# A change to a kernel

A Trainium2 kernel in Tile. Each change is traced through the code before it is run; then its result is given, and at the end why.

## The inputs

From the reference program:

~~~python
D_MODEL = 1024
BATCH = 1
SEQ = 1024
DEPTH = 2
GRID_W = 64
CTX_LEN = 256
HEAD_DIM = 64
ROPE_THETA = 10000.0
EPS = 1e-6
ATTN_SCALE = HEAD_DIM ** -0.5
Q_BLOCK = 128
ATT_WIDTH = D_MODEL // 2
ATT_HEADS = ATT_WIDTH // HEAD_DIM
ATT_KV_HEADS = ATT_HEADS // 4
ATT_GROUP = ATT_HEADS // ATT_KV_HEADS
ATT_KV_WIDTH = ATT_KV_HEADS * HEAD_DIM
POOL_WINDOWS = (2, 4, 8, 16)
POOL_WIDTH = D_MODEL // 4
POOL_GROUP_DIM = POOL_WIDTH // len(POOL_WINDOWS)
NA_WIDTH = D_MODEL // 4
NA_HEADS = NA_WIDTH // HEAD_DIM
NA_KH_MAX = 8
NA_KW = 16
MIX_WIDTH = ATT_WIDTH + POOL_WIDTH + NA_WIDTH
IN_SPLITS = (ATT_WIDTH, ATT_KV_WIDTH, ATT_KV_WIDTH, ATT_WIDTH,
             POOL_WIDTH, POOL_WIDTH,
             NA_WIDTH, NA_WIDTH, NA_WIDTH, NA_WIDTH)
IN_OFFSETS = tuple(int(o) for o in np.cumsum((0,) + IN_SPLITS))
IN_WIDTH = IN_OFFSETS[-1]
SPLIT_POINTS = IN_OFFSETS[1:-1]
kernel_name = "hybrid_parallel_heads_diffusion_block"
_drawn_inputs = setup_inputs
def setup_inputs(seed: int = 0) -> dict:
    key = jax.random.key(seed)
    ks = jax.random.split(key, 16)
    f32 = jnp.float32
    n = lambda k, shape: jax.random.normal(k, shape, f32)
    return {
        "x": n(ks[0], (BATCH, SEQ, D_MODEL)),
        "c": n(ks[1], (BATCH, D_MODEL)),
        "ctx": n(ks[2], (BATCH, CTX_LEN, D_MODEL)),
        "c_ctx": n(ks[3], (D_MODEL,)),
        "norm_gain": 1.0 + 0.02 * n(ks[4], (DEPTH, D_MODEL)),
        "w_mod": 0.5 * D_MODEL ** -0.5 * n(ks[5], (DEPTH, D_MODEL, 3 * D_MODEL)),
        "b_mod": 0.02 * n(ks[6], (DEPTH, 3 * D_MODEL)),
        "w_in": D_MODEL ** -0.5 * n(ks[7], (DEPTH, D_MODEL, IN_WIDTH)),
        "att_q_gain": 1.0 + 0.02 * n(ks[8], (DEPTH, HEAD_DIM)),
        "att_k_gain": 1.0 + 0.02 * n(ks[9], (DEPTH, HEAD_DIM)),
        "pool_w": POOL_GROUP_DIM ** -0.5 * n(ks[10], (DEPTH, len(POOL_WINDOWS), POOL_GROUP_DIM, POOL_GROUP_DIM)),
        "pool_scale": 1.0 + 0.02 * n(ks[11], (DEPTH, POOL_WIDTH)),
        "na_q_gain": 1.0 + 0.02 * n(ks[12], (DEPTH, HEAD_DIM)),
        "na_k_gain": 1.0 + 0.02 * n(ks[13], (DEPTH, HEAD_DIM)),
        "na_rpb": 0.1 * n(ks[14], (DEPTH, NA_HEADS, 2 * NA_KH_MAX - 1, 2 * NA_KW - 1)),
        "w_out": MIX_WIDTH ** -0.5 * n(ks[15], (DEPTH, MIX_WIDTH, D_MODEL)),
    }
def setup_inputs(seed=0):
    import zlib
    import numpy as np
    out = dict(_drawn_inputs(seed))
    spreads = {}
    factors = {'ctx': 5.203,
     'norm_gain': 8.0,
     'b_mod': 4.77,
     'att_q_gain': 8.0,
     'att_k_gain': 8.0,
     'pool_scale': 8.0,
     'na_q_gain': 8.0,
     'na_k_gain': 8.0,
     'na_rpb': 28.187}
    for name, (base, spread) in spreads.items():
        noise = np.random.default_rng([zlib.crc32(name.encode()), seed]).standard_normal(out[name].shape)
        drawn = base * np.exp(spread * noise) if base else spread * noise
        out[name] = __import__('jax').numpy.asarray(drawn.astype(out[name].dtype))
    for name, factor in factors.items():
        out[name] = (out[name] * factor).astype(out[name].dtype)
    return out
~~~

## The kernel

This version passes the check below. Parts that the changes do not touch are left out, as marked.

~~~python
from contextlib import ExitStack
import concourse.bass as bass
import concourse.tile as tile
from concourse import mybir
from concourse._compat import with_exitstack
F32 = mybir.dt.float32
F32R = mybir.dt.float32r
BF16 = mybir.dt.bfloat16
AF = mybir.ActivationFunctionType
ALU = mybir.AluOpType
AX = mybir.AxisListType
PSUM = bass.MemoryType.PSUM
DRAM = bass.MemoryType.DRAM
P = 128
D = 1024
SEQ = 1024
CTX = 256
NT = SEQ + CTX
DEPTH = 2
KT = D // P
NTL = SEQ // P
NTT = NT // P
HD = 64
EPS = 1e-6
NEG = -1e30
PB = 7
QB = 6
GA_AHEAD = 8
C_AQ, C_AK, C_AG, C_BZ, C_NQ, C_NV, C_NG = 0, 512, 768, 1280, 1792, 2304, 2560
POOL_W = (2, 4, 8, 16)
RPB_PAD = 64
RPB_H = 15 * 31
RPB_S = 2 * RPB_PAD + DEPTH * 4 * RPB_H
def na_keys(j):
    if j < 2:
        return 0, 4, 6 - 2 * j
    if j < 6:
        return j - 2, 5, None
    return 4, 4, 14 - 2 * j
class _Env:
    pass
class _Lag:
    def __init__(self):
        self.q = []
    def later(self, k, fn):
        self.q.append((k, fn))
    def tick(self):
        due = [fn for k, fn in self.q if k <= 0]
        self.q = [(k - 1, fn) for k, fn in self.q if k > 0]
        for fn in due:
            fn()
    def flush(self):
        while self.q:
            self.tick()
@with_exitstack
def hybrid_block_kernel(
    ctx: ExitStack,
    tc: tile.TileContext,
    x, c, ctx_in, c_ctx, norm_gain, w_mod, b_mod, w_in, att_q_gain, att_k_gain,
    pool_w, pool_scale, na_q_gain, na_k_gain, na_rpb, w_out,
    k_ident, k_cos, k_sin, k_mask, k_edge, k_sel,
    out,
):
    nc = tc.nc
    PE, ACT, DVE, POOL, SP = nc.tensor, nc.scalar, nc.vector, nc.gpsimd, nc.sync
    def pool(name, bufs=1, space=None, side=None):
        kw = {}
        if space is not None:
            kw["space"] = space
        if space is not DRAM:
            kw["reuse_waits"] = "tile"
        if side is not None:
            kw["side"] = side
        return tc.tile_pool(name=name, bufs=bufs, **kw)
    ACT.preload_act_table_set("natural_log_exp_and_others")
    ctx.enter_context(tc.manual_schedule(engines={mybir.EngineType.PE}))
    dram = ctx.enter_context(pool("dram", 1, DRAM))
    const = ctx.enter_context(pool("const"))
    small = ctx.enter_context(pool("small", 4))
    pss = ctx.enter_context(pool("pss", 1, PSUM))
    ps_b = [pss.tile([P, 512], F32, name=f"ps_b{i}") for i in range(3)]
    ps_c = pss.tile([P, 512], F32, name="ps_c")
    wide = _Env()
    wide.n, wide.b = 0, 0
    wide.px = ctx.enter_context(ExitStack())
    def use_banks(kind):
        wide.px.close()
        wp_ = wide.px.enter_context(pool(f"psw{wide.b}_{wide.n}", 1, PSUM))
        n, w = (4, 512) if kind == "one" else (2, 1024)
        wide.t = [wp_.tile([P, w], F32, name=f"ps_w{i}") for i in range(n)]
    def ps_wide(name):
        wide.n += 1
        return wide.t[wide.n % len(wide.t)]
    ps_pair = ps_bank = ps_wide
    def ps_one(name):
        wide.b += 1
        return ps_b[wide.b % 3]
    def ps_acc(name):
        return ps_c
    def dt_(shape, name, dt=F32):
        return dram.tile(shape, dt, name=name)
    modd = [dt_([2, 3 * D], f"modd{l}") for l in range(DEPTH)]
    rpbd = dt_([64, RPB_S], "rpbd")
    xs = dt_([NTT, P, D], "xs")
    qad = dt_([4, 2, P, NT], "qad")
    kad = dt_([1, 2, P, NT], "kad")
    qnd = dt_([2, 2, P, NT], "qnd")
    knd = dt_([2, 2, P, NT], "knd")
    agd = dt_([4, P, SEQ], "agd")
    agc = dt_([2, P, 512], "agc")
    ngd = dt_([NTT, P, 256], "ngd")
    upd = dt_([2, P, NT], "upd")
    ident = const.tile([P, P], F32, name="ident")
    SP.dma_start(out=ident, in_=k_ident)
    ones = const.tile([P, 64], F32, name="ones")
    DVE.memset(ones, 1.0)
    onec = const.tile([P, 1], F32, name="onec")
    DVE.memset(onec, 1.0)
    cmask = const.tile([P, 64], F32, name="cmask")
    SP.dma_start(out=cmask, in_=k_mask)
    edge = const.tile([P, 2, 16], F32, name="edge")
    gcol = const.tile([P, 4, DEPTH], F32, name="gcol")
    def load_gains():
        for i, g in enumerate((na_k_gain, att_k_gain, att_q_gain, na_q_gain)):
            for hf in range(2):
                SP.dma_start(out=gcol[hf * 64:(hf + 1) * 64, i, :], in_=g.rearrange("l d -> d l"))
        DVE.tensor_scalar(out=gcol[:, 2:4], in0=gcol[:, 2:4], scalar1=0.125, scalar2=None, op0=ALU.mult)
    hh = const.tile([P, KT, NT], F32R, name="hh")
    hl = const.tile([P, KT, NT], F32R, name="hl")
    cvec = const.tile([P, KT, 2], F32, name="cvec")
    acol = const.tile([P, DEPTH, 2, KT], F32, name="acol")
    bcol = const.tile([P, DEPTH, 2, KT], F32, name="bcol")
    nbcol = const.tile([P, DEPTH, 2, KT], F32, name="nbcol")
    def rsqrt(v, n, tag):
        t = small.tile([P, n], F32, tag=tag + "t", name="rs_t")
        y = small.tile([P, n], F32, tag=tag + "y", name="rs_y")
        a = small.tile([P, n], F32, tag=tag + "a", name="rs_a")
        ACT.activation(out=t, in_=v, func=AF.Ln)
        ACT.activation(out=y, in_=t, func=AF.Exp, scale=-0.5)
        DVE.tensor_tensor(out=a, in0=y, in1=y, op=ALU.mult)
        DVE.scalar_tensor_tensor(out=a, in0=a, scalar=-0.5, in1=v, op0=ALU.mult, op1=ALU.mult)
        DVE.scalar_tensor_tensor(out=y, in0=a, scalar=1.5, in1=y, op0=ALU.add, op1=ALU.mult)
        return y
    def sigmoid(dst, src):
        ACT.activation(out=dst, in_=src, func=AF.Exp, scale=-1.0)
        ACT.activation(out=dst, in_=dst, func=AF.Ln, bias=onec)
        ACT.activation(out=dst, in_=dst, func=AF.Exp, scale=-1.0)
    def mod_part(l, c0, wpool, wbufs):
        st = _Env()
        def step(k):
            if k == 0:
                st.b = wpool.tile([P, 256], F32, name="bmod")
# ... lines 153 to 156 left out
            t = wpool.tile([P, D], F32, name="wmod", bufs=wbufs)
# ... lines 158 to 161 left out
            if k == KT - 1:
                m = wpool.tile([P, 256], F32, name="msb")
                for n in range(4):
                    r = slice(32 * n, 32 * n + 2)
                    DVE.tensor_tensor(out=m[r], in0=st.ps[r, 0:256], in1=st.b[r], op=ALU.add)
                    SP.dma_start(out=modd[l][:, c0 + n * 256:c0 + (n + 1) * 256], in_=m[r])
        return [lambda k=k: step(k) for k in range(KT)]
    def mod_cols(l):
        g = small.tile([P, KT], F32, tag="gcol", name="gcol")
        SP.dma_start(out=g, in_=norm_gain[l].rearrange("(k p) -> p k", p=P))
        for v in range(2):
            SP.dma_start(out=bcol[:, l, v, :], in_=modd[l][v, 0:D].rearrange("(k p) -> p k", p=P))
            s = small.tile([P, KT], F32, tag="scol", name="scol")
            SP.dma_start(out=s, in_=modd[l][v, D:2 * D].rearrange("(k p) -> p k", p=P))
            DVE.scalar_tensor_tensor(out=acol[:, l, v, :], in0=s, scalar=1.0, in1=g, op0=ALU.add, op1=ALU.mult)
            DVE.tensor_scalar(out=nbcol[:, l, v, :], in0=bcol[:, l, v, :], scalar1=-1.0, scalar2=None, op0=ALU.mult)
    def rows3(t):
        return t.rearrange("p (k c) -> p k c", c=P)
    def h_norm(n, hp=None):
        ss = small.tile([P, 4], F32, tag="lnss", name="lnss")
        xts, outs = [], []
        def add(xt):
            o = rows3(hp.tile([P, D], F32, name="xn", bufs=4)) if hp else hl[:, :, NTL * P:(NTL + 1) * P]
            i = len(xts)
            xts.append(xt)
            outs.append(o if hp else xt)
            ACT.activation(out=o, in_=xt, func=AF.Square, accum_out=ss[:, i:i + 1])
        def done():
            vv = small.tile([P, 4], F32, tag="lnv", name="lnv")
            DVE.tensor_scalar(out=vv[:, :n], in0=ss[:, :n], scalar1=1.0 / D, scalar2=EPS, op0=ALU.mult, op1=ALU.add)
            y = rsqrt(vv[:, :n], n, "ln")
            for i, xt in enumerate(xts):
                DVE.tensor_scalar(out=outs[i], in0=xt, scalar1=y[:, i:i + 1], scalar2=None, op0=ALU.mult)
            return outs
        return add, done
    def h_norm_all(xts):
        add, done = h_norm(len(xts))
        for xt in xts:
            add(xt)
        return done()
    def h_steps(l, t0, xns, hp, tname="htmp"):
# ... lines 203 to 205 left out
        def step(k):
            ps = ps_one("ps_ht")
            for i in range(n):
                PE.transpose(ps[:, i * P:(i + 1) * P], xns[i][:, k, :], ident)
            a, b, nb = acol[:, l, v, k:k + 1], bcol[:, l, v, k:k + 1], nbcol[:, l, v, k:k + 1]
            dst = hh[:, k, t0 * P:t0 * P + w]
            ACT.activation(out=dst, in_=ps[:, :w], func=AF.Identity, scale=a, bias=b)
            tmp = hp.tile([P, 512], F32, name=tname, bufs=2)
            POOL.tensor_scalar(out=tmp[:, :w], in0=dst.bitcast(F32), scalar1=1.0, scalar2=nb, op0=ALU.mult, op1=ALU.add)
            DVE.scalar_tensor_tensor(out=hl[:, k, t0 * P:t0 * P + w], in0=ps[:, :w], scalar=a, in1=tmp[:, :w],
                                     op0=ALU.mult, op1=ALU.subtract)
        return [lambda k=k: step(k) for k in range(KT)]
    def x_rows(t):
        return x[0, t * P:(t + 1) * P, :] if t < NTL else ctx_in[0, (t - NTL) * P:(t - NTL + 1) * P, :]
    def split_w(pair, raw, cols):
        ACT.activation(out=pair[0][:, cols], in_=raw, func=AF.Copy)
        DVE.tensor_tensor(out=pair[1][:, cols], in0=raw, in1=pair[0][:, cols].bitcast(F32), op=ALU.subtract)
    CHUNKS = ((0, 4), (4, 4), (8, 2))
# ... lines 224 to 230 left out
    def load_x(t0, n, tiles):
        for i, xt in enumerate(tiles):
            SP.dma_start(out=xt, in_=rows3(x_rows(t0 + i)))
        return tiles
    x0 = load_x(0, 4, [rows3(pm.tile([P, D], F32, name="xt", bufs=8)) for _ in range(4)])
    vrow = pm.tile([40, P], F32, name="vrow")
# ... lines 237 to 239 left out
    sel = pm.tile([P, 2], F32, name="sel")
    SP.dma_start(out=sel, in_=k_sel)
    def mod_load(j):
        blk = stg.tile([P, KT, 256], F32, name="wmod", bufs=4)
        for i in range(2):
            SP.dma_start(out=blk[:, :, i * P:(i + 1) * P],
                         in_=w_mod[0, :, i * D + j * P:i * D + (j + 1) * P].rearrange("(k p) c -> p k c", p=P))
        return blk
    def mod_rows(blk):
        ps = ps_acc("ps_mod")
        for k in range(KT):
            g = k % 4 * 32
            PE.matmul(ps[g:g + 32, 0:256], csel[:, k, :], blk[:, k, :], start=(k < 4), stop=(k >= 4))
        m = pm.tile([P, 256], F32, name="mrows", bufs=2)
        ACT.activation(out=m, in_=ps[:, 0:256], func=AF.Copy)
        return m
    def mod_set(j, m):
        ps = ps_one("ps_sel")
        for i in range(2):
            PE.matmul(ps[:, 2 * i:2 * i + 2], m[:, i * P:(i + 1) * P], sel, start=True, stop=True)
        DVE.tensor_scalar(out=acol[:, 0, :, j], in0=ps[:, 2:4], scalar1=vcol[:, 32 + j:33 + j], scalar2=vcol[:, 16 + j:17 + j],
                          op0=ALU.add, op1=ALU.mult)
        DVE.tensor_scalar(out=bcol[:, 0, :, j], in0=ps[:, 0:2], scalar1=vcol[:, 24 + j:25 + j], scalar2=None, op0=ALU.add)
        DVE.tensor_scalar(out=nbcol[:, 0, :, j], in0=bcol[:, 0, :, j], scalar1=-1.0, scalar2=None, op0=ALU.mult)
    blocks = [mod_load(0)]
    ps = ps_one("ps_v")
    PE.transpose(ps[:, 0:40], vrow, ident[0:40, 0:40])
    vcol = pm.tile([P, 40], F32, name="vcol")
    DVE.tensor_copy(vcol, ps[:, 0:40])
    DVE.tensor_scalar(out=vcol[:, 32:40], in0=vcol[:, 32:40], scalar1=1.0, scalar2=None, op0=ALU.add)
    csig = pm.tile([P, 16], F32, name="csig")
# ... lines 271 to 273 left out
    csel = pm.tile([P, KT, 32], F32, name="csel")
# ... lines 275 to 277 left out
    def emit_bias(kz):
        z = kz.tile([64, RPB_PAD], F32, name="rpbz")
        DVE.memset(z, 0.0)
        SP.dma_start(out=rpbd[:, 0:RPB_PAD], in_=z)
        SP.dma_start(out=rpbd[:, RPB_S - RPB_PAD:], in_=z)
        SP.dma_start(out=rpbd[:, RPB_PAD:RPB_S - RPB_PAD],
                     in_=na_rpb.rearrange("l h a b -> (l h a b)").unsqueeze(0).to_broadcast([64, DEPTH * 4 * RPB_H]))
    def head(src, h, kind, cols):
        return src[h // 2, kind, h % 2 * 64:(h % 2 + 1) * 64, cols]
    def load_parts(t, src, h, cols, top=0):
        for kind in range(2):
            i = kind ^ top
            SP.dma_start(out=t[i * 64:(i + 1) * 64].bitcast(F32), in_=head(src, h, kind, cols))
    for l in range(DEPTH):
# ... lines 292 to 302 left out
        def fill(n=1):
            for _ in range(n):
                if todo:
                    todo.pop(0)()
        def load_w_tile(cols, k):
            wh = wp.tile([P, 512], F32R, name="wh", bufs=9)
            wl = wp.tile([P, 512], F32R, name="wl", bufs=9)
            raw = wp.tile([P, 512], F32, name="wraw", bufs=4)
            o = 0
            for c0, w in cols:
                SP.dma_start(out=raw[:, o:o + w], in_=w_in[l, k * P:(k + 1) * P, c0:c0 + w])
                o += w
            split_w((wh, wl), raw[:, :o], slice(0, o))
            return wh, wl
        def load_w(cols):
            return [load_w_tile(cols, k) for k in range(KT)]
        def proj_tok(W, t, n, off=0):
            ps = ps_bank("ps_tok")
            ts_ = slice(t * P, (t + 1) * P)
            for k in range(KT):
                wh, wl = W[k]
                a, b = hh[:, k, ts_], hl[:, k, ts_]
                PE.matmul(ps[:, :n], a, wh[:, off:off + n], start=(k == 0), stop=False)
                PE.matmul(ps[:, :n], a, wl[:, off:off + n], start=False, stop=False)
                PE.matmul(ps[:, :n], b, wh[:, off:off + n], start=False, stop=(k == KT - 1))
            return ps
        def feat_step(ps, W, k, f, t0, n):
            wh, wl = W[k]
            fs, ts_ = slice(f * P, (f + 1) * P), slice(t0, t0 + n)
            PE.matmul(ps[:, :n], wh[:, fs], hh[:, k, ts_], start=(k == 0), stop=False)
            PE.matmul(ps[:, :n], wh[:, fs], hl[:, k, ts_], start=False, stop=False)
            PE.matmul(ps[:, :n], wl[:, fs], hh[:, k, ts_], start=False, stop=(k == KT - 1))
        def proj_feat(W, f, t0, n, bank=None):
            ps = (bank or ps_bank)("ps_feat")
            for k in range(KT):
                feat_step(ps, W, k, f, t0, n)
            return ps
        def silu_to(dst, ps, n, s=None):
            s = s or wp.tile([P, 512], F32, name="sig", bufs=2)
            sigmoid(s[:, :n], ps)
            DVE.tensor_tensor(out=dst, in0=ps, in1=s[:, :n], op=ALU.mult)
        ntok = SEQ if last else NT
        L = ntok + (24 if last else 32)
        streams = [(0, 8, SEQ)] + ([] if last else [(SEQ, 24 + SEQ, CTX)])
        def pool_mix(f):
            z = zt[:, f]
            sa = pb.tile([P, NT + 32], F32, name="sa", tag="sa")
            sb = pb.tile([P, NT + 32], F32, name="sb", tag="sb")
            pl = pb.tile([P, NT], F32, name="pl")
# ... lines 352 to 366 left out
        def pool_out(f, pl):
            wbd = pb.tile([P, P], F32, name="wbd", bufs=2)
# ... lines 369 to 371 left out
            psc = pb.tile([P, 1], F32, name="psc", bufs=2)
            SP.dma_start(out=psc, in_=pool_scale[l, f * P:(f + 1) * P].unsqueeze(1))
            for t0, n in chunks:
                ps = ps_one("ps_pb")
                PE.matmul(ps[:, :n], wbd, pl[:, t0:t0 + n], start=True, stop=True)
                DVE.scalar_tensor_tensor(out=ub[:, f, t0:t0 + n], in0=ps[:, :n], scalar=psc, in1=ub[:, f, t0:t0 + n],
                                         op0=ALU.mult, op1=ALU.mult)
                SP.dma_start(out=upd[f, :, t0:t0 + n], in_=ub[:, f, t0:t0 + n])
        def pool_in(f, t0, n, ps):
            if f < 2:
                o = t0 + (8 if t0 < SEQ else 24)
                ACT.activation(out=zt[:, f, o:o + n], in_=ps[:, :n], func=AF.Copy)
            else:
                silu_to(ub[:, f - 2, t0:t0 + n], ps[:, :n], n)
        if l:
            W = early_w + [load_w_tile([(C_BZ, 512)], k) for k in range(2, KT)]
# ... lines 388 to 403 left out
        else:
            W = []
            banks = [ps_bank("ps_feat") for _ in range(4)]
            rows = None
            x1 = [rows3(pm.tile([P, D], F32, name="xt", bufs=8)) for _ in range(4)]
            for j in range(KT + 4):
# ... lines 410 to 425 left out
                if j == KT:
                    SP.dma_start(out=edge, in_=k_edge)
                    x2 = load_x(NTL, 2, [rows3(pm.tile([P, D], F32, name="xt", bufs=8)) for _ in range(2)])
# ... lines 429 to 439 left out
        if l:
            av = lp.tile([P, NTT, 128], F32, name="av")
        nv = lp.tile([P, NTT, 256], F32, name="nv")
        if not l:
            av = lp.tile([P, NTT, 128], F32, name="av")
# ... lines 445 to 447 left out
        zt = pb.tile([P, 2, NT + 32], F32, name="zt")
        ub = pb.tile([P, 2, NT], F32, name="ub")
        DVE.memset(zt[:, :, 0:8], 0.0)
        DVE.memset(zt[:, :, 8 + SEQ:24 + SEQ], 0.0)
        if not last:
            DVE.memset(zt[:, :, 24 + NT:32 + NT], 0.0)
        for f in range(2):
            pool_in(f, 0, 512, banks[f])
# ... lines 456 to 458 left out
        for t0, n in chunks[1:2]:
            for f in range(4):
                pool_in(f, t0, n, proj_feat(W, f, t0, n, ps_one if l or f == 3 else None))
                fill(3)
        for t0, n in chunks[2:]:
# ... lines 464 to 471 left out
        if l == 0:
# ... lines 473 to 475 left out
            for c0 in (0, D, 2 * D):
                todo += mod_part(1, c0, modp, 2)
            todo.append(lambda: mod_cols(1))
        pb = pbx.enter_context(pool(f"pc{l}", side=left))
        if l == 0:
            emit_bias(pb)
        pl = pool_mix(0)
        W = load_w([(C_NG, 256)])
        if l == 0:
            load_gains()
        for t in range(ntq):
            ps = proj_tok(W, t, 256)
            g = wp.tile([P, 512], F32, name="gate", bufs=2)
# ... lines 489 to 496 left out
        W = load_w([(C_AK, 256), (C_NV, 256)])
        ipx = ExitStack()
        def open_ip():
            env.ip = ipx.enter_context(pool(f"ip{l}", side=left))
            ip = env.ip
            cs, sn = [ip.tile([P, NTL, 64], F32, name=n) for n in ("cos", "sin")]
# ... lines 503 to 505 left out
            for nm, gain in (("k", att_k_gain), ("q", att_q_gain)):
                g = ip.tile([P, 64], F32, name="g" + nm)
# ... lines 508 to 510 left out
                ct = ip.tile([P, NTL, 64], F32, name="ct" + nm)
                st = ip.tile([P, NTL, 64], F32, name="st" + nm)
# ... lines 513 to 522 left out
        def qk_norm(ps, nh, t, rope):
            ip = env.ip
            w = nh * 64
            sq = ip.tile([P, 512], F32, name="sq", bufs=2)
            ACT.activation(out=sq[:, :w], in_=ps, func=AF.Square)
            ss = small.tile([P, 8], F32, tag="qss", name="qss")
            DVE.reduce_sum(out=ss[:, :nh], in_=sq[:, :w].rearrange("p (h d) -> p h d", d=64), axis=AX.X)
            v = small.tile([P, 8], F32, tag="qv", name="qv")
            DVE.tensor_scalar(out=v[:, :nh], in0=ss[:, :nh], scalar1=1.0 / HD, scalar2=EPS, op0=ALU.mult, op1=ALU.add)
            y = rsqrt(v[:, :nh], nh, "qk")
            xn = ip.tile([P, 512], F32, name="qkn", bufs=3)
# ... lines 534 to 539 left out
            r = ip.tile([P, 512], F32, name="qkr", bufs=3)
            r2 = ip.tile([P, 512], F32, name="qkr2", bufs=1)
# ... lines 542 to 553 left out
        def qk_store(xr, np_, t, gain, dst):
            ps = ps_one("ps_qk").rearrange("p (a b) -> p a b", a=4)
            for i in range(np_):
                PE.transpose(ps[:, i, :], xr[:, i * P:(i + 1) * P], ident)
            hi = env.ip.tile([P, 4, P], F32R, name="qkhi", bufs=3)
            lo = env.ip.tile([P, 4, P], F32R, name="qklo", bufs=3)
# ... lines 560 to 570 left out
        for t in list(range(NTL, NTT)) + list(range(NTL)):
# ... lines 572 to 576 left out
            fill()
            lag.later(2, lambda xr=xr, t=t, lat=lat: qk_store(xr, 1, t, None if lat else env.gc["ak"], kad))
            lag.tick()
        W = load_w([(C_AQ, 512)])
        for t in range(ntq):
# ... lines 582 to 584 left out
            fill()
            lag.later(2, lambda xr=xr, t=t, lat=lat: qk_store(xr, 4, t, None if lat else env.gc["aq"], qad))
            lag.tick()
        W = load_w([(C_NQ, 512)])
        for t in range(NTT):
            if t < ntq:
                ps = proj_tok(W, t, 512)
                xr = qk_norm(ps, 8, t, None)
                lag.later(2, lambda xr=xr, t=t: qk_store(xr, 2, t, env.gc["nq"], qnd))
                lag.later(2, lambda xr=xr, t=t: qk_store(xr[:, 256:512], 2, t, env.gc["nk"], knd))
                fill()
            else:
                ps = proj_tok(W, t, 256, 256)
                xr = qk_norm(ps[:, 0:256], 4, t, None)
                lag.later(2, lambda xr=xr, t=t: qk_store(xr, 2, t, env.gc["nk"], knd))
            lag.tick()
        W = load_w([(C_AG, 512)])
        gates = []
        def gate_tok(t):
            ps = proj_tok(W, t, 512)
            g = wp.tile([P, 512], F32, name="gate", bufs=2)
            silu_to(g, ps, 512)
            SP.dma_start(out=agc[t - NTL], in_=g)
        def gate_out(ps, f, t0, n, s=None):
            g = s or wp.tile([P, 512], F32, name="gate", bufs=2)
            silu_to(g, ps, 512, s)
            SP.dma_start(out=agd[f, :, t0:t0 + n], in_=g)
        def gate_feat(f, t0, n):
            gate_out(proj_feat(W, f, t0, n, ps_one if f == 3 else None), f, t0, n)
        gates = [lambda t=t: gate_tok(t) for t in range(NTL, ntq)]
        gates += [lambda f=f, t0=t0, n=n: gate_feat(f, t0, n) for f in range(4) for t0, n in chunks[:2]]
        for g in gates[:2]:
            g()
# ... lines 618 to 622 left out
        akx, attx = ExitStack(), ExitStack()
        ak_ = akx.enter_context(pool(f"attk{l}", side=left))
        tab_bufs = [(ak_.tile([P, 14, 64], F32, name=f"ntab{i}"), ak_.tile([P, 10, 64], F32, name=f"itab{i}")) for i in range(2)]
        def kst():
            return ak_.tile([P, NT], F32R, name="kst", bufs=6)
        def load_high(src, h):
            k1 = kst()
            for i in range(2):
                SP.dma_start(out=k1[i * 64:(i + 1) * 64].bitcast(F32), in_=head(src, h, 1, slice(0, NT)))
            return k1
        def load_gk(g):
            k1, k2 = load_high(kad, g), kst()
            SP.dma_start(out=k2[64:128].bitcast(F32), in_=head(kad, g, 0, slice(0, NT)))
            POOL.memset(k2[0:64].bitcast(F32), 0.0)
            POOL.memset(k2[0:1].bitcast(F32), 1.0)
            return k1, k2
        def na_table(h):
            T, I = tab_bufs[h % 2]
            for qr in range(2):
                off = RPB_PAD + (l * 4 + h) * RPB_H + (1 - qr) * 31 + 15
                SP.dma_start(out=T[qr * 64:(qr + 1) * 64],
                             in_=bass.AP(rpbd.tensor, rpbd.offset + off, [[RPB_S - 1, 64], [31, 14], [1, 64]]))
            DVE.tensor_tensor(out=T, in0=T, in1=cmask.unsqueeze(1).to_broadcast([P, 14, 64]), op=ALU.add)
        def na_inner(h):
            T, I = tab_bufs[h % 2]
            ACT.activation(out=I, in_=T[:, 2:12], func=AF.Copy)
            POOL.memset(I[0:64, 8:10], NEG)
            POOL.memset(I[64:128, 0:1], NEG)
            POOL.memset(I[64:128, 9:10], NEG)
        def load_nq(h, c0, n):
            t = ak_.tile([P, 512], F32R, name="nq", tag="q", bufs=QB)
            load_parts(t[:, :n], qnd, h, slice(c0, c0 + n), 1 - h % 2)
            return t
        cur = {}
        def na_keys_load(pr):
            heads = (2 * pr, 2 * pr + 1)
            k1 = [load_high(knd, h) for h in heads]
            k2 = kst()
            SP.dma_start(out=k2.bitcast(F32), in_=knd[pr, 0])
            cur["k", pr] = [(k1[hi], k2[hi * 64:(hi + 1) * 64]) for hi in range(2)]
        def na_q(pr, cc):
            cur["q", pr, cc] = [load_nq(2 * pr + hi, cc * 512, 512 if cc < 2 else 256) for hi in range(2)]
# ... lines 665 to 670 left out
        def store_u(f, t0, n, u, eng=DVE):
            dst = hh[:, f, t0:t0 + n]
            ACT.activation(out=dst, in_=u, func=AF.Copy)
            eng.tensor_tensor(out=hl[:, f, t0:t0 + n], in0=u, in1=dst.bitcast(F32), op=ALU.subtract)
        def pool_u(f, t0, n):
            u = ap_.tile([P, 512], F32, name="fin", tag="fin", bufs=4)
            SP.dma_start(out=u[:, :n], in_=upd[f, :, t0:t0 + n])
            store_u(4 + f, t0, n, u[:, :n])
        def pair_unit(t, f, qs, ks, kbase, vs, k0, nk, tabs, gsrc):
# ... lines 680 to 685 left out
            def scores(hi):
                q1, q2 = qs(hi)
                k1, k2 = ks[hi]
                S = ps_pair("ps_s")
                segs = [(base, k0 * P, 512 - base), (512, k0 * P + 512 - base, 256)] if nk else []
                segs.append((768, SEQ, 256))
                for o, kc, n in segs:
                    kc -= kbase
                    PE.matmul(S[:, o:o + n], q1, k1[:, kc:kc + n], start=True, stop=False)
                    PE.matmul(S[:, o:o + n], q2, k2[:, kc:kc + n], start=False, stop=True)
                m = small.tile([P, 1], F32, tag="m2", name="m2")
                DVE.reduce_max(out=m, in_=S[:, 768:1024], axis=AX.X)
                if nk:
                    m1 = small.tile([P, 1], F32, tag="m1", name="m1")
                    DVE.tensor_tensor_reduce(out=S[:, base:768], in0=S[:, base:768], in1=tabs[hi], scale=1.0, scalar=m,
                                             op0=ALU.add, op1=ALU.max, accum_out=m1)
                    m = m1
                nm = small.tile([P, 1], F32, tag="nm", name="nm")
                DVE.tensor_scalar(out=nm, in0=m, scalar1=-1.0, scalar2=None, op0=ALU.mult)
                st.s[hi] = S, nm
            def weights(hi):
                if hi == 0:
                    st.gate = ap_.tile([P, P], F32, name="ngate", bufs=3)
                    SP.dma_start(out=st.gate, in_=gsrc)
                    st.rg = ap_.tile([P, P], F32, name="rg", bufs=3)
                S, nm = st.s[hi]
                p = ap_.tile([P, 1024], F32, name="prob", tag="prob", bufs=PB)
                sm = small.tile([P, 1], F32, tag="sm", name="sm")
                ACT.activation(out=p[:, base:1024], in_=S[:, base:1024], func=AF.Exp, bias=nm, accum_out=sm)
                r = small.tile([P, 1], F32, tag="rr", name="rr")
# ... lines 716 to 719 left out
            def transposes(hi):
                p = st.p[hi]
                blocks = [p[:, base + i * P:base + (i + 1) * P] for i in range(nt)] + ([st.rg] if hi else [])
                pt = ap_.tile([P, 1024], F32, name="probt", tag="prob", bufs=PB)
                for i0 in range(0, len(blocks), 4):
                    part = blocks[i0:i0 + 4]
                    T = ps_one("ps_t")
                    for i, b in enumerate(part):
                        PE.transpose(T[:, i * P:(i + 1) * P], b, ident)
                    o = pt[:, i0 * P:(i0 + len(part)) * P]
                    ACT.activation(out=o, in_=T[:, :len(part) * P], func=AF.Copy)
                st.pt[hi] = pt
            def values():
                o_ps = ps_acc("ps_o")
                for i, kt in enumerate(tiles):
                    for hi in range(2):
                        PE.matmul(o_ps[hi * 64:(hi + 1) * 64, 0:P], vs(hi, kt), st.pt[hi][:, i * P:(i + 1) * P],
                                  start=(i == 0), stop=(i == nt - 1))
                u = ap_.tile([P, P], F32, name="una", bufs=2)
                DVE.tensor_tensor(out=u, in0=o_ps[:, 0:P], in1=st.pt[1][:, nt * P:(nt + 1) * P], op=ALU.mult)
                store_u(f, t * P, P, u, POOL)
            return scores, weights, transposes, values
        units, before = [], {}
        for h in range(2):
            before[3 + h] = [lambda h=h: na_inner(h)]
        def early(i, fn):
            before.setdefault(max(i, 0), []).append(fn)
        order = [0, 1, 6, 7, 4, 5, 2, 3] + list(range(NTL, ntq))
        for pr in range(2):
            s0 = len(units)
            units += [("n", pr, t) for t in order]
            early(s0, lambda pr=pr: na_q(pr, 1))
            if not last:
                early(s0 + 4, lambda pr=pr: na_q(pr, 2))
            if pr == 0:
                early(s0 + 2, lambda: na_keys_load(1))
                for h in range(2):
                    early(s0 + 5 + h, lambda h=h: na_table(2 + h))
                early(len(units) - 1, lambda: na_q(1, 0))
                for h in range(2):
                    early(len(units) + 1 + h, lambda h=h: na_inner(2 + h))
            else:
                early(s0 + 4, lambda: gk(0))
        if not last:
            for g in range(2):
                for pr in range(2):
                    early(len(units) - 2, lambda f=2 * g + pr: ctx_q(f))
                    units += [("c", 2 * g + pr, t) for t in range(NTL, NTT)]
        early(len(units) - 4, lambda: gk(1))
        for i, (f, (t0, n)) in enumerate([(f, c) for f in range(2) for c in chunks]):
            early(2 + 2 * i, lambda f=f, t0=t0, n=n: pool_u(f, t0, n))
        def ctx_q(f):
            cur["cq", f] = []
            for hi in range(2):
                t2 = ap_.tile([P, 2, CTX], F32R, name="cq", tag="fin", bufs=4)
                load_parts(t2[:, 0], qad, 2 * f + hi, slice(SEQ, NT))
                POOL.memset(t2[0:64, 1].bitcast(F32), 0.0)
                SP.dma_start(out=t2[64:128, 1].bitcast(F32), in_=head(qad, 2 * f + hi, 1, slice(SEQ, NT)))
                cur["cq", f].append(t2)
        def make_unit(kind, pr, t):
            if kind == "n":
                cc = t // 4
                qt = cur["q", pr, cc]
                ts_ = slice((t - 4 * cc) * P, (t - 4 * cc + 1) * P)
                if t < NTL:
                    k0, nk, tr = na_keys(t)
                    tabs = [[b.rearrange("p a k -> p (a k)") for b in tb] for tb in tab_bufs]
                    tb = [tabs[hi][1] if tr is None else tabs[hi][0][:, tr * 64:tr * 64 + nk * P] for hi in range(2)]
                else:
                    k0, nk, tb = 0, 0, None
                return pair_unit(t, 6 + pr, lambda hi: (qt[hi][:, ts_], qt[hi][hi * 64:(hi + 1) * 64, ts_]), cur["k", pr], 0,
                                 lambda hi, kt: nv[:, kt, (2 * pr + hi) * 64:(2 * pr + hi + 1) * 64], k0, nk, tb,
                                 ngd[t, :, pr * P:(pr + 1) * P])
            f, g = pr, pr // 2
            cq = cur["cq", f]
            ts_ = slice((t - NTL) * P, (t - NTL + 1) * P)
            return pair_unit(t, f, lambda hi: (cq[hi][:, 0, ts_], cq[hi][:, 1, ts_]), [gk(g)] * 2, 0,
                             lambda hi, kt: av[:, kt, g * 64:(g + 1) * 64], 0, 0, None,
                             agc[t - NTL, :, f * P:(f + 1) * P])
        gks = {}
        def gk(g):
            if g not in gks:
                gks[g] = load_gk(g)
            return gks[g]
        def ga_unit(cc, g, pr):
            f = 2 * g + pr
            cs = slice(cc * 512, (cc + 1) * 512)
            st = _Env()
            st.q1, st.q2 = (hh[:, f, cs], hl[:, f, cs]), [None] * 2
            st.p, st.acc = {}, [None] * 2
            def load():
                for hi in range(2):
                    load_parts(st.q1[hi], qad, 2 * f + hi, cs)
            def load2():
                for hi in range(2):
                    st.q2[hi] = ak_.tile([P, 512], F32R, name="gq", tag="q", bufs=QB)
                    load_parts(st.q2[hi], qad, 2 * f + hi, cs)
            def shift(i):
                hi, j = divmod(i, 10)
                if i == 0:
                    load2()
                    st.mx = small.tile([P, 2, 4, 3], F32, tag="gmx", name="gmx")
                q1, mx = st.q1[hi], st.mx[:, hi]
                k1 = gk(g)[0]
                S = ps_one("ps_m")
                if j < 8:
                    qt, half = divmod(j, 2)
                    PE.matmul(S, q1[:, qt * P:(qt + 1) * P], k1[:, half * 512:(half + 1) * 512], start=True, stop=True)
                    DVE.reduce_max(out=mx[:, qt, half:half + 1], in_=S, axis=AX.X)
                    return
                q0 = 2 * (j - 8)
                for i in range(2):
                    PE.matmul(S[:, i * 256:(i + 1) * 256], q1[:, (q0 + i) * P:(q0 + i + 1) * P], k1[:, SEQ:NT], start=True, stop=True)
                DVE.reduce_max(out=mx[:, q0:q0 + 2, 2], in_=S.rearrange("p (a b) -> p a b", a=2), axis=AX.X)
                if hi and j == 9:
                    st.nn = small.tile([P, 8], F32, tag="gnn", name="gnn")
                    DVE.tensor_reduce(out=st.nn, in_=st.mx.rearrange("p h q k -> p (h q) k"), op=ALU.max, axis=AX.X, negate=True)
            def shift_rows():
                T = ps_one("ps_mt")
                PE.transpose(T[0:8, 0:P], st.nn, ident)
                r = ak_.tile([8, P], F32R, name="gmr", bufs=2)
                ACT.activation(out=r, in_=T[0:8, 0:P], func=AF.Copy)
                for hi in range(2):
                    SP.dma_start(out=st.q2[hi][0:1, :].rearrange("o (i p) -> o i p", p=P).bitcast(F32),
                                 in_=r[4 * hi:4 * hi + 4, :].bitcast(F32))
            def scores(hi, kp):
                k1, k2 = gk(g)
                S = ps_pair("ps_st").rearrange("p (a b) -> p a b", a=2)
                for i in range(2):
                    kc = slice((2 * kp + i) * P, (2 * kp + i + 1) * P)
                    PE.matmul(S[:, i, :], k1[:, kc], st.q1[hi], start=True, stop=False)
                    PE.matmul(S[:, i, :], k2[:, kc], st.q2[hi], start=False, stop=True)
                p = ap_.tile([P, 2, 512], F32, name="gp", tag="prob", bufs=PB)
                ACT.activation(out=p, in_=S, func=AF.Exp)
                st.p[hi, kp] = p
                pf = p.rearrange("p a b -> p (a b)")
                if kp == 1:
                    st.acc[hi] = ap_.tile([P, 1024], F32, name="gacc", tag="prob", bufs=PB)
                    POOL.tensor_tensor(out=st.acc[hi], in0=st.p[hi, 0].rearrange("p a b -> p (a b)"), in1=pf, op=ALU.add)
                elif kp > 1:
                    eng = DVE if kp == 4 else POOL
                    eng.tensor_tensor(out=st.acc[hi], in0=st.acc[hi], in1=pf, op=ALU.add)
                if kp == 4:
                    DVE.tensor_tensor(out=st.acc[hi][:, 0:512], in0=st.acc[hi][:, 0:512], in1=st.acc[hi][:, 512:1024], op=ALU.add)
            def values(kp, i):
                if kp == 0 and i == 0:
                    st.o = ps_acc("ps_go")
                kt = 2 * kp + i
                for hi in range(2):
                    PE.matmul(st.o[hi * 64:(hi + 1) * 64, :], av[:, kt, g * 64:(g + 1) * 64], st.p[hi, kp][:, i, :],
                              start=(kt == 0), stop=(kt == NTT - 1))
                if kt == NTT - 1:
                    st.osb = ap_.tile([P, 512], F32, name="gosb", tag="fin", bufs=4)
                    ACT.activation(out=st.osb, in_=st.o, func=AF.Copy)
            def finish():
                s_ps = ps_one("ps_gs")
                for hi in range(2):
                    PE.matmul(s_ps[hi * 64:(hi + 1) * 64, :], ones, st.acc[hi][:, 0:512], start=True, stop=True)
                gt = ap_.tile([P, 512], F32, name="ggate", tag="fin", bufs=4)
                SP.dma_start(out=gt, in_=agd[f, :, cs])
                r0 = ap_.tile([P, 512], F32, name="gr0", tag="fin", bufs=4)
                ACT.activation(out=r0, in_=s_ps, func=AF.Ln)
                ACT.activation(out=r0, in_=r0, func=AF.Exp, scale=-1.0)
                t1 = ap_.tile([P, 512], F32, name="gt1", tag="fin", bufs=4)
                DVE.tensor_tensor(out=t1, in0=s_ps, in1=r0, op=ALU.mult)
                DVE.scalar_tensor_tensor(out=t1, in0=t1, scalar=-2.0, in1=r0, op0=ALU.add, op1=ALU.mult)
                POOL.tensor_tensor(out=gt, in0=gt, in1=st.osb, op=ALU.mult)
                DVE.scalar_tensor_tensor(out=t1, in0=t1, scalar=-1.0, in1=gt, op0=ALU.mult, op1=ALU.mult)
                store_u(f, cc * 512, 512, t1)
            return shift, scores, values, finish, load, shift_rows
        gunits = [ga_unit(cc, g, pr) for cc in range(2) for g in range(2) for pr in range(2)]
        shifts = []
        for i, u in enumerate(gunits):
            own = [lambda u=u, j=j: u[0](j) for j in range(20)]
            shifts += own[:2] + ([gunits[i - 1][5]] if i else []) + own[2:]
        shifts.append(gunits[-1][5])
        for i in range(2):
            early(len(units) - 12, gunits[i][4])
        use_banks("pair")
        first = make_unit(*units[0])
        for hi in range(2):
            first[0](hi)
        last_gate = 3, 512, 512
        ps_gate = proj_feat(W, *last_gate, ps_acc)
        wst.close()
        prex = ExitStack()
        pre = prex.enter_context(pool(f"pre{l}", side=right))
        ap_ = attx.enter_context(pool(f"attp{l}", side=right))
        prev = [None, None]
        nun = len(units)
        n_shifts = 7 if last else 10
        n_ahead = 21 + GA_AHEAD
        def shift_step(n, least=0):
            for _ in range(n):
                if len(shifts) > least:
                    shifts.pop(0)()
        n_all = len(shifts)
        for n, u in enumerate(units + [None, None]):
            for fn in before.get(n, ()):
                fn()
            fns = (make_unit(*u) if n else first) if u else None
            p1, p2 = prev
            for hi in range(2):
                if fns and n:
                    fns[0](hi)
                if p1:
                    p1[2](hi)
                if fns:
                    fns[1](hi)
                if hi == 0 and n >= nun - n_shifts:
                    shift_step(1, n_all - n_ahead)
            shift_step(2 if n >= nun - n_shifts else 0, n_all - n_ahead)
            if n == 1:
                gate_out(ps_gate, *last_gate, tab_bufs[0][1].rearrange("p a k -> p (a k)")[:, 0:512])
            if p2:
                p2[3]()
            prev = [fns, p1]
        shift_step(n_ahead - (n_all - len(shifts)))
        wo = [(pre.tile([P, D], F32R, name="woh0"), pre.tile([P, D], F32R, name="wol0"))]
        for i in range(2):
            raw = pre.tile([P, 512], F32, name="woraw")
            SP.dma_start(out=raw, in_=w_out[l, 0:P, i * 512:(i + 1) * 512])
            split_w(wo[0], raw, slice(i * 512, (i + 1) * 512))
        nu = len(gunits)
        for i in range(nu):
            _, scores, values, finish, _, _ = gunits[i]
            pv = gunits[i - 1] if i else None
            if i + 2 < nu:
                gunits[i + 2][4]()
            for kp in range(5):
                lagv = None
                if kp:
                    lagv = lambda h, kp=kp: values(kp - 1, h)
                elif pv:
                    lagv = lambda h: pv[2](4, h)
                scores(0, kp)
                shift_step(1)
                if lagv:
                    lagv(0)
                    lagv(1)
                shift_step(2 if kp == 4 else 1)
                scores(1, kp)
                shift_step(2)
                if kp == 2 and pv:
                    pv[3]()
        gunits[-1][2](4, 0)
        gunits[-1][2](4, 1)
        akx.close()
        lay.close()
        opx, oprx = ExitStack(), ExitStack()
        op = opx.enter_context(pool(f"op{l}", side=left))
        def wo_tiles(k):
            return op.tile([P, D], F32R, name=f"woh{k}"), op.tile([P, D], F32R, name=f"wol{k}")
        if l:
            wo += [wo_tiles(k) for k in range(1, KT)]
            raws = [op.tile([P, D], F32, name=f"woraw{i}") for i in range(3)][::-1]
        else:
            raws = [op.tile([P, D], F32, name=f"woraw{i}") for i in range(2)]
            w7 = wo_tiles(KT - 1)
            wo += [wo_tiles(k) for k in range(1, KT - 1)] + [w7]
            raws.append(op.tile([P, D], F32, name="woraw2"))
        def load_wo(k):
            raw = raws[(k - 1) % 3]
            SP.dma_start(out=raw, in_=w_out[l, k * P:(k + 1) * P, :])
            split_w(wo[k], raw, slice(0, D))
        for k in range(1, 3):
            load_wo(k)
        gunits[-1][3]()
        attx.close()
        opr = oprx.enter_context(pool(f"opr{l}", side=right))
        for k in range(3, KT):
            load_wo(k)
        gb = opr.tile([P, D], F32, name="gateb")
        y = opr.tile([P, D], F32, name="yg")
        def proj_out(t):
            ps = ps_pair("ps_y").rearrange("p (a b) -> p a b", a=2)
            ts_ = slice(t * P, (t + 1) * P)
            def step(k):
                oh, ol = wo[k]
                a, b = hh[:, k, ts_], hl[:, k, ts_]
                for i2 in range(2):
                    cs = slice(i2 * 512, (i2 + 1) * 512)
                    PE.matmul(ps[:, i2, :], a, oh[:, cs], start=(k == 0), stop=False)
                    PE.matmul(ps[:, i2, :], a, ol[:, cs], start=False, stop=False)
                for i2 in range(2):
                    PE.matmul(ps[:, i2, :], b, oh[:, i2 * 512:(i2 + 1) * 512], start=False, stop=(k == KT - 1))
            return ps.rearrange("p a b -> p (a b)"), step
        ochunks = CHUNKS[:2] if last else (CHUNKS[2],) + CHUNKS[:2]
        todo = []
        pair = None
        for t0, n in ochunks:
            if t0 != 4:
                SP.dma_start(out=gb, in_=modd[l][0 if t0 < NTL else 1, 2 * D:3 * D].unsqueeze(0).to_broadcast([P, D]))
            if not last:
                add, done = h_norm(n, opr)
            for i in range(n):
                t = t0 + i
                ts_ = slice(t * P, (t + 1) * P)
                xt = opr.tile([P, D], F32, name="xr", bufs=4)
                SP.dma_start(out=xt, in_=x_rows(t) if l == 0 else xs[t])
                if pair is None:
                    pair = [proj_out(t + i2) for i2 in range(2)]
                    for k in range(KT):
                        for _, f in pair:
                            f(k)
                    ps = pair.pop(0)[0]
                elif pair:
                    ps = pair.pop(0)[0]
                elif last and t == NTL - 1:
                    for c0, w in ((0, 512), (512, 256), (768, 256)):
                        ps, cs = ps_one("ps_y"), slice(c0, c0 + w)
                        for k in range(KT):
                            a, b = hh[:, k, ts_], hl[:, k, ts_]
                            PE.matmul(ps[:, :w], a, wo[k][0][:, cs], start=(k == 0), stop=False)
                            PE.matmul(ps[:, :w], a, wo[k][1][:, cs], start=False, stop=False)
                            PE.matmul(ps[:, :w], b, wo[k][0][:, cs], start=False, stop=(k == KT - 1))
                        DVE.tensor_tensor(out=y[:, cs], in0=ps[:, :w], in1=gb[:, cs], op=ALU.mult)
                        DVE.tensor_tensor(out=xt[:, cs], in0=xt[:, cs], in1=y[:, cs], op=ALU.add)
                        SP.dma_start(out=out[0, ts_, cs], in_=xt[:, cs])
                    continue
                else:
                    ps, f = proj_out(t)
                    for k in range(KT):
                        f(k)
                        if todo and k in ((5, 6, 7) if i == 0 else (0, 2, 4, 6)):
                            todo.pop(0)()
                        if not last and t == NTL - 1 and k == 3:
                            early_w = []
                            for j in range(2):
                                w2 = pre.tile([P, D], F32R, name=("woh0", "wol0")[j])
                                w2 = w2[:, 0:512], w2[:, 512:1024]
                                raw = pre.tile([P, 512], F32, name="woraw")
                                SP.dma_start(out=raw, in_=w_in[l + 1, j * P:(j + 1) * P, C_BZ:C_BZ + 512])
                                split_w(w2, raw, slice(0, 512))
                                early_w.append(w2)
                DVE.tensor_tensor(out=y, in0=ps, in1=gb, op=ALU.mult)
                DVE.tensor_tensor(out=xt, in0=xt, in1=y, op=ALU.add)
                if last:
                    SP.dma_start(out=out[0, ts_, :], in_=xt)
                    continue
                if t < NTL:
                    SP.dma_start(out=xs[t], in_=xt)
                add(rows3(xt))
            if not last:
# ... lines 1064 to 1067 left out
def _constants():
# ... lines 1069 to 1074 left out
    for a, pos in enumerate((t // 64, t % 64)):
        ang = pos.astype(np.float32)[:, None] * inv[None, :]
        for hf in range(2):
            cos[:, a, hf] = np.cos(ang)
            sin[:, a, hf] = np.sin(ang) * np.float32(-1.0 if hf == 0 else 1.0)
    tok = lambda m: np.ascontiguousarray(m.reshape(NTL, P, 64).transpose(1, 0, 2))
    col = np.arange(64)
    c0 = np.clip(col - 8, 0, 48)
    okc = (col[None, :] >= c0[:, None]) & (col[None, :] < c0[:, None] + 16)
    mask = np.tile(np.where(okc, 0.0, NEG).astype(np.float32), (2, 1))
# ... lines 1085 to 1093 left out
_INS = ['x', 'c', 'ctx', 'c_ctx', 'norm_gain', 'w_mod', 'b_mod', 'w_in', 'att_q_gain', 'att_k_gain',
        'pool_w', 'pool_scale', 'na_q_gain', 'na_k_gain', 'na_rpb', 'w_out']
_OUTS = [((1, 1024, 1024), 'float32')]
def kernel(**inputs):
# ... lines 1098 to 1104 left out
    for name in _INS:
        a = _np.ascontiguousarray(inputs[name])
        arrays[f"in_{name}_dram"] = a
        args.append(nc.dram_tensor(f"in_{name}_dram", a.shape, _mybir.dt.from_np(a.dtype), kind="ExternalInput").ap())
    for name, a in _constants().items():
        arrays[f"in_{name}_dram"] = a
        args.append(nc.dram_tensor(f"in_{name}_dram", a.shape, _mybir.dt.from_np(a.dtype), kind="ExternalInput").ap())
    for i, (shape, dtype) in enumerate(_OUTS):
        dt = _mybir.dt.from_np(_np.dtype(dtype))
        args.append(nc.dram_tensor(f"out_{i}_dram", shape, dt, kind="ExternalOutput").ap())
# ... lines 1115 to 1120 left out
~~~

## The check

Each version is built for the chip and then run in the instruction-level simulator with its race detector on. The run must end, and the outputs must be finite and agree with the reference within bounds. A version can fail by a data race, a semaphore race, a deadlock, NaN or inf, wrong values, a read of memory that it has not written, or a refusal by the build. The simulator fills memory that was never written with NaN and refuses most reads of bytes that still belong to an earlier tile. Tile gives a tile its slot at its first write; tiles of one tag take their slots in the order in which the code first writes them, while other ready work may be reordered; a deadlock over slots is found when the kernel is built.

## Change 1, to the kernel above

~~~diff
--- before.py
+++ after.py
@@ -26,6 +26,7 @@
 PB = 7
 QB = 6
 GA_AHEAD = 8
+GA_SHIFTS = ((1, 0, 2), (2, 1, 2), (1, 1, 2), (3, 0, 3), (1, 1, 1))
 C_AQ, C_AK, C_AG, C_BZ, C_NQ, C_NV, C_NG = 0, 512, 768, 1280, 1792, 2304, 2560
 POOL_W = (2, 4, 8, 16)
 RPB_PAD = 64
@@ -854,7 +855,7 @@
                 st.p[hi, kp] = p
                 pf = p.rearrange("p a b -> p (a b)")
                 if kp == 1:
-                    st.acc[hi] = ap_.tile([P, 1024], F32, name="gacc", tag="prob", bufs=PB)
+                    st.acc[hi] = ak_.tile([P, NT], F32, name="gacc", tag="kst", bufs=6)[:, 0:1024]
                     POOL.tensor_tensor(out=st.acc[hi], in0=st.p[hi, 0].rearrange("p a b -> p (a b)"), in1=pf, op=ALU.add)
                 elif kp > 1:
                     eng = DVE if kp == 4 else POOL
@@ -871,10 +872,12 @@
                 if kt == NTT - 1:
                     st.osb = ap_.tile([P, 512], F32, name="gosb", tag="fin", bufs=4)
                     ACT.activation(out=st.osb, in_=st.o, func=AF.Copy)
+            def sums():
+                st.s = ps_one("ps_gs")
+                for hi in range(2):
+                    PE.matmul(st.s[hi * 64:(hi + 1) * 64, :], ones, st.acc[hi][:, 0:512], start=True, stop=True)
             def finish():
-                s_ps = ps_one("ps_gs")
-                for hi in range(2):
-                    PE.matmul(s_ps[hi * 64:(hi + 1) * 64, :], ones, st.acc[hi][:, 0:512], start=True, stop=True)
+                s_ps = st.s
                 gt = ap_.tile([P, 512], F32, name="ggate", tag="fin", bufs=4)
                 SP.dma_start(out=gt, in_=agd[f, :, cs])
                 r0 = ap_.tile([P, 512], F32, name="gr0", tag="fin", bufs=4)
@@ -886,7 +889,7 @@
                 POOL.tensor_tensor(out=gt, in0=gt, in1=st.osb, op=ALU.mult)
                 DVE.scalar_tensor_tensor(out=t1, in0=t1, scalar=-1.0, in1=gt, op0=ALU.mult, op1=ALU.mult)
                 store_u(f, cc * 512, 512, t1)
-            return shift, scores, values, finish, load, shift_rows
+            return shift, scores, values, finish, load, shift_rows, sums
         gunits = [ga_unit(cc, g, pr) for cc in range(2) for g in range(2) for pr in range(2)]
         shifts = []
         for i, u in enumerate(gunits):
@@ -942,28 +945,27 @@
             split_w(wo[0], raw, slice(i * 512, (i + 1) * 512))
         nu = len(gunits)
         for i in range(nu):
-            _, scores, values, finish, _, _ = gunits[i]
+            _, scores, values, finish, _, _, _ = gunits[i]
             pv = gunits[i - 1] if i else None
             if i + 2 < nu:
                 gunits[i + 2][4]()
             for kp in range(5):
-                lagv = None
-                if kp:
-                    lagv = lambda h, kp=kp: values(kp - 1, h)
-                elif pv:
-                    lagv = lambda h: pv[2](4, h)
+                n0, n1, n2 = GA_SHIFTS[kp]
                 scores(0, kp)
-                shift_step(1)
-                if lagv:
-                    lagv(0)
-                    lagv(1)
-                shift_step(2 if kp == 4 else 1)
+                shift_step(n0)
+                if kp == 1 and pv:
+                    pv[2](4, 0)
+                    pv[2](4, 1)
+                    pv[6]()
+                    pv[3]()
+                elif kp in (2, 4):
+                    for j in range(4):
+                        values(kp - 2 + j // 2, j % 2)
+                shift_step(n1)
                 scores(1, kp)
-                shift_step(2)
-                if kp == 2 and pv:
-                    pv[3]()
-        gunits[-1][2](4, 0)
-        gunits[-1][2](4, 1)
+                shift_step(n2)
+        for f in (lambda: gunits[-1][2](4, 0), lambda: gunits[-1][2](4, 1), gunits[-1][6]):
+            f()
         akx.close()
         lay.close()
         opx, oprx = ExitStack(), ExitStack()
~~~

### Trace

**Step 1. The diff, hunk by hunk.**
- `GA_SHIFTS`: five triples, a new module constant.
- `st.acc[hi]`: moves from `ap_` tag `"prob"` (PB = 7) to `ak_` tag `"kst"` (6 slots), shape `[P, NT]` F32, viewed `[:, 0:1024]`.
- `finish`: its two `ones` matmuls move to a new `sums()`, which keeps the bank in `st.s`.
- The returned tuple grows to seven entries.
- Main loop: new interleave of `scores`, `shift_step` and `values`; the previous unit's `values(4, ·)`, `sums` and `finish` run at kp 1.
- Tail: last unit's `values(4, ·)` and `sums` run before `akx.close()`.

**Step 2. Names and tuple indices.** Uses are `u[0]` shift, `[2]` values, `[3]` finish, `[4]` load, `[5]` shift_rows and `[6]` sums. Appending leaves 0 to 5 in place, and the seven-name unpack matches. In `ga_unit`, `st` carries q1, q2, p, acc, mx, nn, o and osb, so `st.s` collides with nothing; `pair_unit`'s `st.s` belongs to another unit's state. The tail's loop variable `f` is in the outer scope; `store_u(f, cc * 512, 512, t1)` uses `ga_unit`'s local `f = 2 * g + pr`. Closed.

**Step 3. How many kst slots are left for gacc?** `na_keys_load` takes three tiles: two `load_high` and one `kst()`. Two pairs take six. `load_gk` takes two, so gk(0) and gk(1) take four more and live until the last scores. gk(0) gets two of pair 0's slots; gk(1) gets the third and one from pair 1. Two pair 1 slots remain, freed when pair 1's NA scores end. All four gk tiles are written in code before the first `scores(0, 1)`: `early(len(units) - 4, lambda: gk(1))`. Unit 0's acc[0] and acc[1] take the two free slots. Size per partition is 1280 × 4 = 5120 bytes for both dtypes, so the tag does not grow.

**Step 4. Does unit i+1's acc[0] deadlock on unit i's?** With two slots, `POOL.tensor_tensor(out=st.acc[hi], ...)` in `scores(0, 1)` of unit i+1 is coded before `pv[6]()`, the last reader of unit i's acc. So this Pool write waits for a later PE instruction. PE is in code order: scores(0,1) matmuls, `shift_step(2)`, `pv[2](4, 0)`, `pv[2](4, 1)`, `sums`. Does any of these need the waiting Pool add?
- scores(0,1) needs one of two wide banks, freed by the exp of p(0,0). That exp needs a prob slot only.
- The shifts need a ps_b bank, freed by `DVE.reduce_max`, and q1 and k1.
- `values(4, ·)` needs unit i's p(·,4), from ACT.
- `sums` needs unit i's acc, whose Pool adds at kp 1 to 3 and DVE adds at kp 4 precede the waiting add in code.

None needs it. After `sums`, acc(i,0) and acc(i,1) are both released, and acc(i+1,1) is first written in scores(1,1), after that. Tag order is gk tiles, acc(0,0), acc(0,1), acc(1,0), …; among the acc tiles it agrees with release order.

**Step 5. Can the prob slots close the cycle instead?** The blocked Pool add holds p(0,0) and p(0,1) of unit i+1. Live prob tiles just before `sums` are p(0,4), p(1,4) of the old unit and p(0,0), p(1,0), p(0,1) of the new one: five. The old p(·,2) and p(·,3) had their values at kp 4, and their Pool adds do not wait on this slot. Seven slots hold five.
- Later, at kp 2 before its values: p(0,0), p(1,0), p(0,1), p(1,1), p(0,2) are five, the old pair having been read at kp 1.
- At kp 4: p(0,2), p(1,2), p(0,3), p(1,3), p(0,4) are five.

gacc no longer takes two of the seven. The slack covers it.

**Step 6. Values order and ps_c.** kp 2 runs `values(kp - 2 + j // 2, j % 2)`: (0,0), (0,1), (1,0), (1,1), kt 0 to 3. kp 4 runs kt 4 to 7. kt 8 and 9 run at the next unit's kp 1, or in the tail. All ten occur once, `start` at kt 0 and `stop` at kt 9. Each needs both heads' p: at kp 2, p(1,1) exists; at kp 4, p(1,3) exists. The previous unit's kt 9 and its `gosb` copy at kp 1 precede `values(0, 0)` at kp 2 on the same `ps_c`, so two groups are never open together. The two hi outputs lie on partitions 0–63 and 64–127; as the Trainium skill's PSUM page states, `has_written` clearing goes by quadrant, so they do not disturb each other.

**Step 7. Shift counts.** Sums per kp are 3, 5, 4, 6, 3 = 21; the old code had four times 4 plus 5 = 21. The list holds 20 + 7 × 21 + 1 = 168. `n_ahead` is 29. Unit i's `shift_rows` sits at index 22 + 21i, and 29 + 21i steps are done when unit i starts, so q2's row 0 is written in code before it is read (i = 0: 22 < 29; i = 7: 169 − 0-based check needed). Correction for i = 7: there is no `own[:2]` before it, so it is the last index, 167, and 176 steps would be available; done.

Unit i+2's `load2` is index 41 + 21i, the 13th step of unit i, at kp 3. Live "q" tiles then are those of units i, i+1 and i+2: six of six; unit i−1's last scores are past. Its q1 load was issued at unit i's start by `gunits[i + 2][4]()`.

**Step 8. Sums bank and the split from finish.** `sums` takes a ps_b tile; `finish` follows at once in the loop, reading it with ACT Ln and a DVE multiply. Later shifts rotate three ps_b tiles and reach that bank at the third call, waiting for those reads by tracked dependencies on the same tile. Can those reads stall? They need "fin" tiles: osb, gt, r0 and t1 are four, and the prior unit's four are released by its own finish, which needs no later PE work.

In the tail, between `gunits[-1][6]` and `gunits[-1][3]()` only `load_wo` runs, with no `ps_one`, so `st.s` is intact.

**Step 9. Does closing `ak_` free acc too early?** The last `sums` is emitted before `akx.close()`, and `finish` no longer reads `st.acc`; it reads `st.s`, `st.osb`, `agd` and "fin" tiles in `ap_`, which stays open until `attx.close()`. The new `op` pool's writes on acc's bytes must wait for acc's release, that is for `sums`, which depends on nothing in `op`.

**Step 10. Finish against hh/hl.** `store_u(f, cc * 512, 512, t1)` overwrites the unit's q1. Its readers are its shifts and scores, all coded before the next unit's kp 1. Each unit has its own (f, cc), so the earlier position hits no other q1.

**Step 11. Operand rules and unwritten bytes.** The Pool adds have all operands in SBUF, as the skill's rule that GpSimd cannot reach PSUM requires. Only columns 0:1024 of gacc are written, and only 0:1024 are read; 1024:1280 go unread. Left-out lines of `pair_unit` and around the first key loads remain unseen; nothing printed turns on them.

**Step 12. Weighing.** No fault was found. The riskiest access is unit i+1's acc[0] write on the two remaining kst slots, coded ahead of the `sums` that frees them; it closes because `pv[6]()` and all PE work before it need no result of that write, and five live prob tiles fit seven slots. The forecast is that the version will pass.

Verdict before the run: it passes the check (chance of passing: 89 in 100).

### Result

The version passed the check. It also gave the right result on a Trainium2 chip.

## Why change 1 passed

A near version produced NaN or inf:

~~~text
NonfiniteError: dt.float32@ps_b0_69_set:[[512, 128], [1, 512]]_acted has 32608 nan elements, 49.755859375%
~~~

From that version to this one:

~~~diff
--- before.py
+++ after.py
@@ -958,4 +958,5 @@
                     pv[2](4, 1)
                     pv[6]()
+                    pv[3]()
                 elif kp in (2, 4):
                     for j in range(4):
@@ -964,6 +965,4 @@
                 scores(1, kp)
                 shift_step(n2)
-                if kp == 1 and pv:
-                    pv[3]()
         for f in (lambda: gunits[-1][2](4, 0), lambda: gunits[-1][2](4, 1), gunits[-1][6]):
             f()
~~~

The easiest break is the gap between `sums()` and `finish`. `sums()` leaves its result in a `ps_one` bank, `ps_one` turns through three fixed tiles (`wide.b % 3`), and every shift takes one. The printed version calls `pv[3]()` directly after `pv[6]()`. The Ln and the DVE multiply on `st.s` are therefore coded before any further shift, and a later shift that takes this bank waits for them.

The near version moved `pv[3]()` behind `scores(1, kp)` and `shift_step(n2)`. At kp 1 `GA_SHIFTS` gives (2, 1, 2), so 1 + 2 = 3 shifts followed `sums()`, and the third took the same bank. With i = 1 that is `shift(15)` of unit 2, which fills the bank with signed q·k products. `finish` then computed `AF.Ln` of these. The message fits: a `ps_b0` tile of [128, 512] under an activation, with 32608 of 65536 elements NaN, about the share of negative scores. The message gives no instruction id, but the two versions differ only in where `pv[3]()` stands, and this Ln is the only activation in `finish` that reads a `ps_b` tile.

The rule is Tile's dependency tracking: it orders conflicting accesses to one tile as coded, so, matmuls of different PE row tiles apart, a fixed tile overwritten before its read in code is no race, only lost data.

The trace in hindsight. The forecast was right. Step 8 decided it: the bank is reached "at the third call", and "`finish` follows at once in the loop". It did not count that exactly three calls follow the place of `sums()` within kp 1, and step 12 named the kst slots as the riskiest access; the near run shows the bank to be at least as exposed.

Step 3 is false, harmlessly, in "live until the last scores" for all four gk tiles: gk(0)'s pair is last read by `gunits[5]`; only gk(1)'s lasts to `gunits[7]`. That frees slots.

Recounted and right: 21 shifts per unit, 168 in the list, 29 ahead, load2 as the 13th step, five prob tiles of seven.

The result settles the open doubt about a kst deadlock, since the build succeeded. Step 11 left `pair_unit`'s unseen lines open; no conclusion rested on them.

To carry over. When a matmul is split from the code that reads its PSUM tile, and fixed tiles are handed out in rotation, count the allocator calls between the two in code order. Here the reader must come before the third `ps_one` call.
